# A change to a kernel

A Trainium2 kernel in raw Bass. Each change is traced through the code before it is run; then its result is given, and at the end why.

## The inputs

From the reference program:

~~~python
D_MODEL = 1024
BATCH = 1
SEQ = 256
DEPTH = 2
N_MIXERS = 3
GRID_W = 64
Q_BLOCK = 128
EPS = 1e-6
D_FF = 2816
FFN_RES = 0.5
DIFF_HEAD_DIM = 64
DIFF_HEADS = D_MODEL // (2 * DIFF_HEAD_DIM)
ROPE_THETA = 500000.0
ROPE_DIMS = DIFF_HEAD_DIM // 4
NA_HEAD_DIM = 64
NA_HEADS = D_MODEL // NA_HEAD_DIM
NA_WIN_H = 8
NA_WIN_W = 16
GQA_HEAD_DIM = 64
GQA_Q_HEADS = D_MODEL // GQA_HEAD_DIM
GQA_KV_HEADS = GQA_Q_HEADS // 4
AXIAL_THETA = 10000.0
N_A = len(range(0, DEPTH, N_MIXERS))
N_B = len(range(1, DEPTH, N_MIXERS))
N_C = len(range(2, DEPTH, N_MIXERS))
DEPTH_2 = 1
HEAD_DIM = 64
N_MOBA_HEADS = 8
N_FOX_HEADS = 8
MOBA_WIDTH = N_MOBA_HEADS * HEAD_DIM
FOX_WIDTH = N_FOX_HEADS * HEAD_DIM
MOBA_BLOCK = 256
MOBA_TOPK = 3
Q_CHUNK = 128
ROPE_DIM = HEAD_DIM // 4
D_FF_2 = 11 * D_MODEL // 4
CONV_WIDTH = 3
NORM_EPS = 1e-6
N_BRANCH = 2
NEG_INF = -1e30
IN_SPLITS = (MOBA_WIDTH, MOBA_WIDTH, MOBA_WIDTH, FOX_WIDTH, FOX_WIDTH, FOX_WIDTH, N_FOX_HEADS, N_BRANCH * D_MODEL)
def setup_inputs(seed=0):
    out = dict(first_inputs(seed))
    for name, value in second_inputs(seed + 1).items():
        if name != "x":
            out[name + "_2"] = value
    return out
def setup_inputs(seed=0):
    import zlib
    import numpy as np
    out = dict(_drawn_inputs(seed))
    spreads = {}
    factors = {'attn_norm_g_2': 8.0,
     'b_forget_2': 8.0,
     'b_gate_2': 5.538,
     'moba_q_norm_g_2': 8.0,
     'moba_k_norm_g_2': 8.0,
     'fox_q_norm_g_2': 8.0,
     'fox_k_norm_g_2': 8.0,
     'ffn_norm_g_2': 6.829,
     'ffn_conv_b_2': 8.0}
    for name, (base, spread) in spreads.items():
        noise = np.random.default_rng([zlib.crc32(name.encode()), seed]).standard_normal(out[name].shape)
        drawn = base * np.exp(spread * noise) if base else spread * noise
        out[name] = __import__('jax').numpy.asarray(drawn.astype(out[name].dtype))
    for name, factor in factors.items():
        out[name] = (out[name] * factor).astype(out[name].dtype)
    return out
~~~

## The kernel

This version passes the check below. Parts that the changes do not touch are left out, as marked.

~~~python
from contextlib import ExitStack
import concourse.bass as bass
from concourse import mybir
F32 = mybir.dt.float32
F32R = mybir.dt.float32r
ALU = mybir.AluOpType
ACT = mybir.ActivationFunctionType
AX_X = mybir.AxisListType.X
P = 128
S = 256
NT = S // P
D = 1024
KT = D // P
F = 2816
FC = 256
NCH = F // FC
FT = F // P
RING = 6
DMA2 = 32
UP = KT // 2
# ... lines 21 to 23 left out
GW = 64
GR = S // GW
NAH = 16
# ... lines 27 to 29 left out
SPLIT = (0, 1, 3, 4, 5, 7, 8, 11)
XB = [sum(8 if q in SPLIT else 4 for q in range(r)) for r in range(12)]
C_ID, C_ROPE, C_WIN, C_CAUS, C_TRI, C_FLIP, C_HEAD, C_END = 0, 128, 192, 256, 384, 896, 1024, 1032
B_ATTN, B_FFN, B_SUB, B_CONV, B_END = 0, 8, 16, 17, 17 + 4 * 22
def build(nc, x, norm_g, ffn1_wg, ffn1_wu, ffn1_wd, ffn2_wg, ffn2_wu, ffn2_wd, diff_w_in, diff_w_out,
# ... lines 35 to 39 left out
    with ctx:
# ... lines 41 to 45 left out
        whi = sb("whi", [P, RING, 2, 512], F32R)
        wlo = sb("wlo", [P, RING, 2, 512], F32R)
        h = sb("h", [P, NT, D])
        xhi = sb("xhi", [P, KT, S], F32R)
        xlo = sb("xlo", [P, KT, S], F32R)
        thi = sb("thi", [P, 2, S], F32R)
        tlo = sb("tlo", [P, 2, S], F32R)
# ... lines 53 to 57 left out
        sqa = sb("sqa", [P, D])
        aux = sb("aux", [P, 8192])
        gpost = sb("gpost", [P, D])
        ex = sb("ex", [P, 3, 2, S])
# ... lines 62 to 73 left out
        ssx = sb("ssx", [P, NT])
# ... lines 75 to 95 left out
        ident = cst[:, C_ID:C_ID + P]
# ... lines 97 to 107 left out
        nab = aux[:, :].rearrange("p (t h c) -> p t h c", t=NT, h=NAH)
        gates = aux[:, 0:4096].rearrange("p (t c) -> p t c", t=NT)
# ... lines 110 to 115 stand in the diff
        scratch = nc.dram_tensor("rpb_scratch", (240, 127), F32, kind="Internal").ap()
        s_dma = [sem(f"unit_landed{i}") for i in range(RING)]
        s_hi = sem("hi_done")
        s_lo = sem("lo_done")
        s_used = sem("unit_used")
# ... lines 121 to 124 left out
        s_yt = sem("y_bank_done")
# ... lines 126 to 131 left out
        s_src = sem("xt_source_ready")
        s_tr = sem("xt_transposed")
        s_xh = sem("xt_hi")
        s_xl = sem("xt_lo")
        s_ssx = sem("pre_norm_sum")
# ... lines 137 to 140 left out
        s_hth = sem("hidden_hi")
        s_htl = sem("hidden_lo")
# ... lines 143 to 198 left out
        def bank(b, t=0, w=2):
# ... lines 200 to 202 left out
        def slot(n0):
            return n0 % RING
        def load(sp, n0, it, dsts_srcs):
            s = slot(n0)
            sp.wait_ge(s_lo, n0 + 1 + RING * it)
            for dst, src in dsts_srcs(raw[:, s]):
                sp.dma_start(dst, src).then_inc(s_dma[s], 16)
        def hi(act, n0, it=0):
            if isinstance(it, int) and n0 + RING * it >= N_UNITS:
                return
            s = slot(n0)
            act.wait_ge(s_dma[s], DMA2 * (n0 // RING + 1) + DMA2 * it)
            act.wait_ge(s_used, n0 + 1 + RING * it)
            nc.scalar.copy(whi[:, s], raw[:, s]).then_inc(s_hi, 1)
        def lo(dve, n0, it=0):
            if isinstance(it, int) and n0 + RING * it >= N_UNITS:
                return
            s = slot(n0)
            dve.wait_ge(s_hi, n0 + 1 + RING * it)
            nc.vector.tensor_tensor(wlo[:, s], raw[:, s], whi[:, s].bitcast(F32), ALU.subtract).then_inc(s_lo, 1)
        def mm3(outs, ahi, alo, s, i, start, stop):
            last = None
            for t in range(NT):
# ... lines 226 to 228 left out
                last = nc.tensor.matmul(outs[t], alo[:, c], whi[:, s, i], start=False, stop=stop)
            return last
        def rounded_first(pe, r, ins, s):
            pe.wait_ge(s_xh, XB[r] + 1)
            for i, (k, outs, start) in enumerate(ins):
                for t in range(NT):
                    c = slice(t * P, (t + 1) * P)
                    nc.tensor.matmul(outs[t], xhi[:, k, c], whi[:, s, i], start=start, stop=False)
                    nc.tensor.matmul(outs[t], xhi[:, k, c], wlo[:, s, i], start=False, stop=False)
            pe.wait_ge(s_xl, XB[r] + 1)
            for i, (k, outs, start) in enumerate(ins):
# ... lines 240 to 285 stand in the diff
            for i in range(2):
                k = 2 * j + i
                last = mm3([ps[:, b] for b in banks], xhi[:, k], xlo[:, k], s, i, k == 0, k == KT - 1)
            last.then_inc(s_used, 1)
        def row_unit(pe, n0, it, ahi, alo, base, start, stop, between=None):
            s = slot(n0)
            pe.wait_ge(s_lo, RING + n0 + 1 + RING * it)
            for i in range(2):
                last = mm3([ps[:, base + i], ps[:, base + 2 + i]], ahi, alo, s, i, start, stop)
                if i == 0 and between is not None:
                    between()
            last.then_inc(s_used, 1)
        def last_rows(pe, n0, acts, base, ready=None):
            for u in range(2):
                pe.wait_ge(s_lo, RING + n0 + u + 1)
            for idx, u in ((0, 0), (1, 0), (0, 1), (1, 1), (2, 0), (2, 1), (3, 0), (3, 1)):
                t, i = idx // 2, idx % 2
                c = slice(t * P, (t + 1) * P)
                ahi, alo = acts[u]
                if idx == 0 and u == 1 and ready is not None:
                    pe.wait_ge(*ready)
# ... lines 307 to 309 left out
                last = nc.tensor.matmul(o, alo[:, c], whi[:, w, i], start=False, stop=u == 1)
                if idx == 3:
                    last.then_inc(s_used, 1)
                elif u == 1:
                    last.then_inc(s_yt, 1)
        def y_bank(eng, yt, last, idx):
            if idx < 3:
                eng.wait_ge(s_yt, 3 * (yt - 1) + idx + 1)
            else:
                eng.wait_ge(s_used, used(last))
        def keep_warm(pe, count, out_):
            for _ in range(count):
                nc.tensor.matmul(out_, ident, ident, start=True, stop=True)
        def xt_pe(pe, r, src, reverse=False, base=Z):
            if base == Y:
                pe.wait_ge(s_src, 4 * r)
            for t in range(NT):
                if t:
                    keep_warm(pe, 6, ps[:, base + 3, P:2 * P])
                for k in range(KT):
# ... lines 330 to 333 left out
                    ins = nc.tensor.matmul(o, a, flip, start=True, stop=True) if reverse else nc.tensor.transpose(o, a, ident)
                    if t == NT - 1 and k % 2 == 1:
                        ins.then_inc(s_tr, 1)
        def split_act(act, r, gain, t, b):
            act.wait_ge(s_tr, 4 * r + 2 * t + b + 1)
            for k in range(4):
                ins = nc.scalar.activation(xhi[:, 4 * b + k, t * P:(t + 1) * P], turned(t, 4 * b + k),
                                           ACT.Copy, scale=gain(4 * b + k))
                if k % 2:
                    ins.then_inc(s_xh, 1)
        def split_dve(dve, r, gain, t, b):
            for k in range(4):
                if k % 2 == 0:
                    dve.wait_ge(s_xh, XB[r] + 4 * t + 2 * b + k // 2 + 1)
                c = slice(t * P, (t + 1) * P)
                ins = nc.vector.scalar_tensor_tensor(
                    out=xlo[:, 4 * b + k, c], in0=turned(t, 4 * b + k), scalar=gain(4 * b + k),
                    in1=xhi[:, 4 * b + k, c].bitcast(F32), op0=ALU.mult, op1=ALU.subtract)
                if k % 2:
                    ins.then_inc(s_xl, 1)
        def xt_act(act, r, gain, late=None, base=Z):
            for b in range(4):
                act.wait_ge(s_tr, 4 * r + b + 1)
                if gain is None:
                    ins = nc.scalar.copy(xhi[:, 2 * b:2 * b + 2, :].rearrange("p k c -> p (k c)"), ps[:, base + b])
                else:
                    for i in range(2):
                        ins = nc.scalar.activation(xhi[:, 2 * b + i], ps[:, base + b, i * S:(i + 1) * S], ACT.Copy,
                                                   scale=gain(2 * b + i))
                ins.then_inc(s_xh, 1)
                if b == 1 and late is not None:
                    hi(act, late)
        def xt_dve(dve, r, gain, late=None, base=Z):
            for b in range(4):
                dve.wait_ge(s_xh, XB[r] + b + 1)
                if gain is None:
                    ins = nc.vector.tensor_tensor(xlo[:, 2 * b:2 * b + 2, :].rearrange("p k c -> p (k c)"), ps[:, base + b],
                                                  xhi[:, 2 * b:2 * b + 2, :].rearrange("p k c -> p (k c)").bitcast(F32),
                                                  ALU.subtract)
                else:
                    for i in range(2):
                        ins = nc.vector.scalar_tensor_tensor(
                            out=xlo[:, 2 * b + i], in0=ps[:, base + b, i * S:(i + 1) * S], scalar=gain(2 * b + i),
                            in1=xhi[:, 2 * b + i].bitcast(F32), op0=ALU.mult, op1=ALU.subtract)
                ins.then_inc(s_xl, 1)
                if b in (1, 3) and late is not None:
                    lo(dve, late - (b == 1))
        def gainA(layer, j):
            return lambda k: gA[:, (layer * 6 + j) * KT + k:(layer * 6 + j) * KT + k + 1]
        def gainB(c0):
# ... lines 384 to 393 stand in the diff
            def done(self, ins):
                ins.then_inc(self.s, 1)
                self.n += 1
                self.eng.wait_ge(self.s, self.n)
        def rstd(steps, out_, ss, n, factor=1.0):
            g = 1.0 / (factor * factor)
            w = out_.shape[-1]
            steps.done(nc.gpsimd.tensor_scalar(out_, ss, g / n, EPS * g, ALU.mult, ALU.add))
            return nc.gpsimd.tensor_tensor(out_, out_, nh[:, 0:w], ALU.pow)
# ... lines 403 to 423 stand in the diff
            pool.wait_ge(s_kz, 2 * m + 1)
            nc.gpsimd.memset(kT1[0:HD], 0.0).then_inc(s_kz, 1)
            pool.wait_ge(s_kz, 2 * m + 2)
        def post_pool(pool, steps, q, factor):
            for t in range(NT):
                pool.wait_ge(s_ssy, 4 * q + 2 * t + 2)
# ... lines 430 to 435 stand in the diff
                cols = [slice(0, 512), slice(512, 1024)]
# ... lines 437 to 458 stand in the diff
                        (dst[:, :, FC:2 * FC], wu.rearrange("(k p) f -> p k f", p=P)[:, 2 * j:2 * j + 2, bass.ds(c * FC, FC)])]
# ... lines 460 to 464 left out
        def ffn_sp(sp, n0, wg, wu, wd, gain=None, after=None):
# ... lines 466 to 474 left out
            if gain is not None:
                post_gain(sp, gain)
            for j in range(2):
                down_unit(sp, n0 + 64 + j, 0, wd, (NCH - 1) * FC + j * P)
# ... lines 479 to 485 stand in the diff
            turn(0)
            gate_up(pe, n0 + 4, 0, range(2, UP))
            def body(it, start):
                pe.wait_ge(s_htl, b + 2 * it + 2)
                if early and not start:
                    row_unit(pe, n0 + 8, it, thi[:, 0], tlo[:, 0], Y, start, False, lambda: turn(it + 1))
                else:
                    row_unit(pe, n0 + 8, it, thi[:, 0], tlo[:, 0], Y, start, False)
# ... lines 494 to 499 stand in the diff
            if early:
                keep_warm(pe, 6, ps[:, Z, 0:P])
            pe.wait_ge(s_htl, b + 2 * NCH - 1)
            last_rows(pe, n0 + 64, [(thi[:, j], tlo[:, j]) for j in range(2)], Y, (s_htl, b + 2 * NCH))
        def rows_used(eng, n0, c, j):
# ... lines 505 to 511 stand in the diff
                for j in range(2):
                    for t in range(NT):
# ... lines 514 to 522 stand in the diff
                    nc.scalar.activation(silu[:, t], ps[:, base + t, 0:FC], ACT.Silu, scale=rx[:, t:t + 1]).then_inc(s_si, 1)
# ... lines 524 to 536 stand in the diff
                for j in range(3):
                    hi(act, n0 + RING + 4 + j, it)
                swish(n0 + 7 + RING * it)
# ... lines 540 to 546 stand in the diff
            def gated(c, base=Z):
                for t in range(NT):
                    dve.wait_ge(s_si, 2 * b + 2 * c + t + 1)
                    nc.vector.scalar_tensor_tensor(out=hs[:, t], in0=ps[:, base + t, FC:2 * FC], scalar=rx[:, t:t + 1],
# ... lines 551 to 562 stand in the diff
                for j in range(3):
                    lo(dve, n0 + RING + 4 + j, it)
                gated(it + 1)
# ... lines 566 to 572 stand in the diff
                for j in range(UP):
# ... lines 574 to 586 left out
        def tops_act(act, n0, units=range(UP)):
            for j in units:
                hi(act, n0 + RING + j)
        def tops_dve(dve, n0, units=range(UP)):
            for j in units:
                lo(dve, n0 + RING + j)
        def evac_act(act, m, n0, e, r, order):
            act.wait_ge(s_used, used(n0 + UP * e + 3))
# ... lines 595 to 598 left out
        def evac_dve(dve, m, n0, e, r, order):
            dve.wait_ge(s_used, used(n0 + UP * e + 3))
            if e == 0:
# ... lines 602 to 609 stand in the diff
                    rounded_first(pe, r, [(0, [ps[:, base + i], ps[:, base + 2 + i]], True) for i in range(2)], slot(n0))
# ... lines 611 to 617 stand in the diff
        B2_ORDER = [0, 1, 3, 4, 2, 5]
        TASKS = [(p, t) for t in range(NT) for p in range(8)]
        NTASK = len(TASKS)
        NEX = 3
# ... lines 622 to 628 left out
        def qk_turn(pe, m, kind, which):
            for bk in range(4):
                if which == 1:
                    pe.wait_ge(s_qta, 4 * m + bk + 1)
                for p in (2 * bk, 2 * bk + 1):
                    c0 = qk_cols(kind, p)[which]
                    for t in range(NT):
                        o = ps[:, Y + bk, (p % 2) * S + t * P:(p % 2) * S + (t + 1) * P]
                        a = qkv[:, t, c0:c0 + P]
                        if kind == "na" and which == 0:
                            ins = nc.tensor.matmul(o, a, flip, start=True, stop=True)
                        else:
                            ins = nc.tensor.transpose(o, a, ident)
                ins.then_inc(s_qt, 1)
# ... lines 643 to 687 left out
            def turn(i):
                p, t = TASKS[i]
                if i == 0:
                    pe.wait_ge(s_qa, 6 * m + 6)
                    pe.wait_ge(s_qv, 6 * m + 6)
                    if kind == "b2":
                        pe.wait_ge(s_g, 8)
                if kind == "diff":
                    pe.wait_ge(s_a, b + i + 1)
                else:
                    pe.wait_ge(s_ex, 2 * (b + i + 1))
                if i >= 2:
                    pe.wait_ge(s_ate, b + i - 1)
                for c in range(1 if kind == "diff" else 2):
                    for st in range(keys(kind, t)):
                        ins = nc.tensor.transpose(ps[:, Z + 2 + i % 2, (2 * c + st) * P:(2 * c + st + 1) * P],
                                                  ex[:, i % NEX, c, st * P:(st + 1) * P], ident)
                ins.then_inc(s_at, 1)
# ... lines 706 to 762 left out
        def attn_dve(dve, steps, m, kind, between):
# ... lines 764 to 787 left out
            for i in range(NTASK + 1):
# ... lines 789 to 807 left out
                if i >= 1 and kind == "diff":
# ... lines 809 to 814 left out
                    nc.vector.scalar_tensor_tensor(out=ex[:, j % NEX, 0], in0=ex[:, j % NEX, 1], scalar=wgt[:, 1:2],
                                                   in1=ex[:, j % NEX, 0], op0=ALU.mult, op1=ALU.add).then_inc(s_a, 1)
# ... lines 817 to 828 left out
        def rope_dve(dve, steps, c0, groups):
            tmp = [qT[:, 0:4, :].rearrange("p k c -> p (k c)")[:, 0:groups * 16].rearrange("p (g c) -> p g c", c=16),
                   qT[:, 4:8, :].rearrange("p k c -> p (k c)")[:, 0:groups * 16].rearrange("p (g c) -> p g c", c=16)]
            for t in range(NT):
# ... lines 833 to 839 left out
                last = nc.vector.tensor_tensor(v[:, :, 0:16], tmp[0], tmp[1], ALU.add)
# ... lines 841 to 857 stand in the diff
                pe.wait_ge(s_ug, 2 * c + 2)
                for g in range(2):
                    for j in range(2):
                        for t in range(NT):
                            ins = nc.tensor.transpose(ps[:, Z + 2 + g, j * S + t * P:j * S + (t + 1) * P],
                                                      ug[:, t, g * FC + j * P:g * FC + (j + 1) * P], ident)
                ins.then_inc(s_ut, 1)
            ffn_pe_with(pe, 4, n0, 11, turn, early=True)
        def conv_ffn_act(act):
            n0 = n["f4"]
            def copy_up(last, base=Z):
                act.wait_ge(s_used, used(last))
                for t in range(NT):
                    nc.scalar.activation(ug[:, t], ps[:, base + t], ACT.Copy, scale=rx[:, t:t + 1]).then_inc(s_ug, 1)
# ... lines 872 to 880 left out
            def hidden(c, j):
                act.wait_ge(s_cc, 2 * c + j + 1)
                rows_used(act, n0, c, j)
                nc.scalar.copy(thi[:, j], cv2[:, j]).then_inc(s_hth, 1)
# ... lines 885 to 892 left out
            def body(it):
                for j in range(3):
                    hi(act, n0 + RING + 4 + j, it)
                copy_up(n0 + 7 + RING * it)
                hi(act, n0 + RING + 7, it)
                conv(it + 1)
                for j in range(2):
                    hidden(it + 1, j)
                    hi(act, n0 + RING + 8 + j, it)
            chunks(act, n0, body)
        def conv_ffn_dve(dve, steps):
# ... lines 904 to 921 left out
            def hidden(c, j):
                dve.wait_ge(s_hth, 2 * b + 2 * c + j + 1)
                nc.vector.tensor_tensor(tlo[:, j], cv2[:, j], thi[:, j].bitcast(F32), ALU.subtract).then_inc(s_htl, 1)
# ... lines 925 to 929 left out
            def body(it):
                for j in range(4):
                    lo(dve, n0 + RING + 4 + j, it)
                conv(it + 1)
                for j in range(2):
                    hidden(it + 1, j)
                    lo(dve, n0 + RING + 8 + j, it)
# ... lines 937 to 944 left out
        N_UNITS = at
# ... lines 946 to 950 left out
        def post_gain(sp, q):
# ... lines 952 to 954 left out
            sp.dma_start(gpost[:], norm_g[i, j:j + 1, :].broadcast_to([P, D])).then_inc(s_gp, 16)
        @block.sync
        def _(sp):
            sp.dma_start(cst[:, 0:P], const_pack[:, 0:P]).then_inc(s_cst, 16)
            sp.dma_start(h[:, 0, 0:512], x[0, 0:P, 0:512]).then_inc(s_x[0], 16)
# ... lines 960 to 966 stand in the diff
            post_gain(sp, 1)
            row_sp(sp, n["out0"], diff_w_out[0], D)
            ffn_sp(sp, n["f1"], *ffn_w[1], 2)
            ffn_sp(sp, n["f2"], *ffn_w[2], 3)
# ... lines 971 to 981 left out
            for idx in range(4):
                t, c = idx // 2, slice((idx % 2) * 512, (idx % 2 + 1) * 512)
                sp.wait_ge(s_src, FINAL_SRC - 3 + idx)
# ... lines 985 to 987 left out
        def _(pool):
            steps = Steps(pool, s_p)
            pool.dma_start(rowsB[B_ATTN:B_ATTN + 8], attn_norm_g_2.rearrange("a (k c) -> (a k) c", c=P)).then_inc(s_rowsB, 16)
            pool.dma_start(rowsB[B_FFN:B_FFN + 8], ffn_norm_g_2.rearrange("a (k c) -> (a k) c", c=P)).then_inc(s_rowsB, 16)
# ... lines 992 to 1004 left out
            for r in range(GR):
                t, half = r // 2, r % 2
                for kr in range(GR):
                    src = bass.AP(scratch.tensor, (7 - r + kr) * 127, [[1, GW], [15 * 127, NAH], [1, GW]])
# ... lines 1009 to 1028 left out
            for i in range(NAP):
                t, rows = i // (NAP // NT), NAH * GR * NT // NAP
                pool.wait_ge(s_used, used(n["f1"] + 3 * i))
# ... lines 1032 to 1041 left out
            pool.dma_start(bgate, b_gate_2.rearrange("a b c -> a (b c)").broadcast_to([P, 2 * D])).then_inc(s_aux2, 16)
# ... lines 1043 to 1055 left out
        def _(act):
            act.dma_start(rowsA, norm_g.rearrange("i j (k c) -> (i j k) c", c=P)).then_inc(s_rows, 16)
            act.wait_ge(s_gT, 1)
            nc.scalar.copy(gA[:], ps[:, Y + 2, 0:96]).then_inc(s_gev, 1)
# ... lines 1060 to 1080 stand in the diff
                    evac_act(act, m, n0, e, r, IN_ORDER)
                if m == 0:
# ... lines 1083 to 1087 left out
                def between(i):
                    if i == 2:
                        evac_act(act, m, n0, 5, r, IN_ORDER)
# ... lines 1091 to 1122 stand in the diff
                tops_act(act, n0 + UP * e)
                evac_act(act, 2, n0, e, 6, B2_ORDER)
            act.wait_ge(s_qa, 16)
            act.wait_ge(s_qv, 16)
            for k in range(4):
                if k == 3:
                    act.wait_ge(s_ss, 5)
                nc.scalar.activation(sq4[k], qkv[:, k // 2, (k % 2) * 1536:(k % 2) * 1536 + D],
                                     ACT.Square).then_inc(s_sq, 1)
# ... lines 1132 to 1141 left out
            nc.scalar.copy(cH, ps[:, Y, 0:S]).then_inc(s_fh, 1)
# ... lines 1143 to 1153 left out
            for g in (0, 1):
                nc.scalar.activation(gates[:, :, g * D:(g + 1) * D], gates[:, :, g * D:(g + 1) * D],
                                     ACT.Sigmoid).then_inc(s_sg, 1)
# ... lines 1157 to 1183 stand in the diff
            dve.wait_ge(s_cst2, 16)
            dve.wait_ge(s_rx, 1)
            ffn_dve(dve, 0, n["f0"])
            post_dve(dve, steps, 0, n["f0"] + 65, 1, gainA(0, 2))
# ... lines 1188 to 1211 left out
            steps.done(nc.vector.tensor_tensor(lam[:, 5:6], lam[:, 3:4], lam[:, 2:3], ALU.subtract))
            steps.done(nc.vector.tensor_scalar(lam[:, 4:5], lam[:, 5:6], -LAM_INIT, None, ALU.add))
            dve.wait_ge(s_gev, 2)
            nc.vector.tensor_scalar(gB[:, B_SUB:B_SUB + 1], gB[:, B_SUB:B_SUB + 1], 1.0 - LAM_INIT, None,
# ... lines 1216 to 1222 stand in the diff
            ffn_dve(dve, 1, n["f1"])
            post_dve(dve, steps, 2, n["f1"] + 65, 4, gainA(1, 0))
            dve.wait_ge(s_rx, 4)
            ffn_dve(dve, 2, n["f2"])
            post_dve(dve, steps, 3, n["f2"] + 65, 5, gainA(1, 2))
            between = qkv_dve(1, n["qkv1"], 4, False)
# ... lines 1229 to 1235 stand in the diff
            ffn_dve(dve, 3, n["f3"])
            post_dve(dve, steps, 5, n["f3"] + 65, 8, gainB(B_ATTN))
            n0, ng = n["qkv2"], n["gates"]
            nc.vector.tensor_copy(identr, ident).then_inc(s_idr, 1)
            nc.vector.tensor_copy(causr, caus).then_inc(s_idr, 1)
            dve.wait_ge(s_wfh, 1)
            nc.vector.tensor_tensor(wfx[:, :, 8:16], wf[:], wfx[:, :, 0:8].bitcast(F32), ALU.subtract).then_inc(s_wfl, 1)
# ... lines 1243 to 1255 left out
            def gate_logits(c):
                dve.wait_ge(s_used, used(ng + UP * c + 3))
# ... lines 1258 to 1296 left out
            nc.vector.tensor_tensor(cB[96:128], cH[96:128].bitcast(F32), ps[96:128, Y, 0:S], ALU.subtract).then_inc(s_fcv, 1)
# ... lines 1298 to 1312 left out
            dve.wait_ge(s_used, used(n["bra"] + 3))
# ... lines 1314 to 1318 left out
            for idx in range(4):
                t, c = idx // 2, slice((idx % 2) * 512, (idx % 2 + 1) * 512)
                y_bank(dve, 7, n["brb"] + 3, idx)
                if idx >= 2:
                    dve.wait_ge(s_src, 36 + idx - 1)
                steps.done(nc.vector.tensor_tensor(sqa[:, c], gates[:, t, D + (idx % 2) * 512:D + (idx % 2 + 1) * 512], ps[:, Y + idx], ALU.mult))
                nc.vector.tensor_tensor(osb[:, t, c], osb[:, t, c], sqa[:, c], ALU.add).then_inc(s_src, 1)
# ... lines 1326 to 1334 stand in the diff
            pe.sem_inc(s_used, RING)
            pe.wait_ge(s_cst, 16)
            keep_warm(pe, 5, ps[:, Y + 3, 0:P])
            pe.wait_ge(s_rows, 16)
            nc.tensor.transpose(ps[:, Y + 2, 0:96], rowsA, ident[0:96, 0:96]).then_inc(s_gT, 1)
# ... lines 1340 to 1346 stand in the diff
                    chunk_pe(pe, m, n0, e, range(UP))
                if kind == "diff":
# ... lines 1349 to 1357 left out
                    if i == 2:
                        chunk_pe(pe, m, n0, 5, range(3, UP))
# ... lines 1360 to 1372 stand in the diff
                    pe.wait_ge(s_qa, 17 + c)
                    pe.wait_ge(s_qv, 17 + c)
# ... lines 1375 to 1378 left out
            def forget_logits(t):
                c = slice(t * P, (t + 1) * P)
                o = ps[:, Y, t * 16:t * 16 + 16]
                for k in range(KT):
                    nc.tensor.matmul(o, xhi[:, k, c], wfx[:, k], start=k == 0, stop=False)
                    ins = nc.tensor.matmul(o, xlo[:, k, c], wfx[:, k], start=False, stop=k == KT - 1)
                ins.then_inc(s_fz, 1)
# ... lines 1386 to 1395 left out
            for t in range(NT):
                ins = nc.tensor.matmul(ps[:, Y, 0:S], lf4[:, t], tri[:, t], start=t == 0, stop=t == NT - 1)
            ins.then_inc(s_fc, 1)
# ... lines 1399 to 1410 left out
            xt_pe(pe, 9, o_sb, base=Y)
            proj_pe(pe, n["bra"], 9, 4, Z, 0, early=False)
# ... lines 1413 to 1419 stand in the diff
    c = np.zeros((P, C_END), np.float32)
    c[:, C_ID:C_ID + P] = np.eye(P, dtype=np.float32)
# ... lines 1422 to 1464 left out
~~~

## The check

Each version is built for the chip and then run in the instruction-level simulator with its race detector on. The run must end, and the outputs must be finite and agree with the reference within bounds. A version can fail by a data race, a semaphore race, a deadlock, NaN or inf, wrong values, a read of memory that it has not written, or a refusal by the build. The simulator fills memory that was never written with NaN and refuses most reads of bytes that still belong to an earlier tile.

## Change 1, to the kernel above

~~~diff
--- before.py
+++ after.py
@@ -110,6 +110,8 @@
         bgate = aux[:, 4096:6144]
         head_row = cst[:, C_HEAD:C_HEAD + 8]
         sq4 = [sqa[:]] + [qT[:, 4 * i:4 * i + 4, :].rearrange("p k c -> p (k c)") for i in range(2)] + [sqa[:]]
+        thiB, tloB = xhi[:, KT - 2:KT], xlo[:, KT - 2:KT]
+        junk = ex[:].rearrange("p a b c -> p (a b c)")[:, 0:D]
         pad = qT[0:120, :, :].rearrange("p k c -> p (k c)")[:, 0:254].rearrange("p (a c) -> p a c", a=2)
         ps = ctx.enter_context(nc.psum_tensor("ps", [P, 8, 512], F32))
         Y, Z = 0, 4
@@ -240,46 +242,69 @@
                 for t in range(NT):
                     last = nc.tensor.matmul(outs[t], xlo[:, k, t * P:(t + 1) * P], whi[:, s, i], start=False, stop=False)
             last.then_inc(s_used, 1)
-        def half_unit(pe, n0, r, j, t):
+        def rounded_part(pe, n0, r, j, t):
             s, c, o = slot(n0 + j), slice(t * P, (t + 1) * P), ps[:, Y + t]
             pe.wait_ge(s_hi, n0 + j + 1)
             pe.wait_ge(s_xh, XB[r] + 4 * t + j + 1)
             for i in range(2):
                 nc.tensor.matmul(o, xhi[:, 2 * j + i, c], whi[:, s, i], start=j == 0 and i == 0, stop=False)
+            pe.wait_ge(s_lo, RING + n0 + j + 1)
+            for i in range(2):
+                nc.tensor.matmul(o, xhi[:, 2 * j + i, c], wlo[:, s, i], start=False, stop=False)
+        def rest_part(pe, n0, r, j, t):
+            s, c, o = slot(n0 + j), slice(t * P, (t + 1) * P), ps[:, Y + t]
             pe.wait_ge(s_xl, XB[r] + 4 * t + j + 1)
             for i in range(2):
-                nc.tensor.matmul(o, xlo[:, 2 * j + i, c], whi[:, s, i], start=False, stop=False)
-            pe.wait_ge(s_lo, RING + n0 + j + 1)
-            for i in range(2):
-                last = nc.tensor.matmul(o, xhi[:, 2 * j + i, c], wlo[:, s, i], start=False, stop=j == UP - 1 and i == 1)
-            if t == NT - 1:
-                last.then_inc(s_used, 1)
+                last = nc.tensor.matmul(o, xlo[:, 2 * j + i, c], whi[:, s, i], start=False, stop=j == UP - 1 and i == 1)
+            return last
         def turned(t, k):
             return ps[:, Z + k // 2, (k % 2) * S + t * P:(k % 2) * S + (t + 1) * P]
-        def turn_half(pe, r, src, t, b):
+        def turn_half(pe, r, t, b):
             if r == 0:
                 pe.wait_ge(s_x[2 if t else b], 16)
             else:
                 pe.wait_ge(s_src, 4 * (r - 1) + 2 * t + b + 1)
+            if t:
+                pe.wait_ge(s_xl, XB[r] + 2 * b + 2)
             for k in range(4):
-                ins = nc.tensor.transpose(turned(t, 4 * b + k),
-                                          src[:, t, (4 * b + k) * P:(4 * b + k + 1) * P], ident)
+                ins = nc.tensor.transpose(turned(t, 4 * b + k), h[:, t, (4 * b + k) * P:(4 * b + k + 1) * P], ident)
             ins.then_inc(s_tr, 1)
         def first_chunk(pe, n0, r, mid=None):
-            turn_half(pe, r, h, 0, 0)
-            if r == 0:
-                keep_warm(pe, 8, ps[:, Y + 3, 0:P])
-            half_unit(pe, n0, r, 0, 0)
-            turn_half(pe, r, h, 0, 1)
-            half_unit(pe, n0, r, 1, 0)
-            half_unit(pe, n0, r, 2, 0)
-            turn_half(pe, r, h, 1, 0)
+            rounded_part(pe, n0, r, 0, 0)
+            turn_half(pe, r, 0, 1)
+            for j in range(1, UP):
+                rounded_part(pe, n0, r, j, 0)
+            turn_half(pe, r, 1, 0)
             if mid is not None:
                 mid()
-            half_unit(pe, n0, r, 3, 0)
-            turn_half(pe, r, h, 1, 1)
+            rest_part(pe, n0, r, 0, 0)
+            rest_part(pe, n0, r, 1, 0)
+            turn_half(pe, r, 1, 1)
+            rest_part(pe, n0, r, 2, 0)
+            rest_part(pe, n0, r, 3, 0)
             for j in range(UP):
-                half_unit(pe, n0, r, j, 1)
+                rounded_part(pe, n0, r, j, 1)
+                rest_part(pe, n0, r, j, 1).then_inc(s_used, 1)
+        def held_rows(pe, units, base, r):
+            for t in range(NT):
+                c = slice(t * P, (t + 1) * P)
+                for u, (n0, ahi, alo, ready) in enumerate(units):
+                    if t == 0:
+                        pe.wait_ge(s_lo, RING + n0 + 1)
+                        if ready is not None:
+                            pe.wait_ge(*ready)
+                    elif u == len(units) - 1:
+                        turn_half(pe, r, 0, 0)
+                    s, end = slot(n0), u == len(units) - 1
+                    for i in range(2):
+                        o = ps[:, base + 2 * t + i]
+                        nc.tensor.matmul(o, ahi[:, c], whi[:, s, i], start=False, stop=False)
+                        nc.tensor.matmul(o, ahi[:, c], wlo[:, s, i], start=False, stop=False)
+                        last = nc.tensor.matmul(o, alo[:, c], whi[:, s, i], start=False, stop=end)
+                        if end and (t == 0 or i == 0):
+                            last.then_inc(s_yt, 1)
+                    if t == 1:
+                        last.then_inc(s_used, 1)
         def col_unit(pe, n0, it, j, banks):
             s = slot(n0)
             pe.wait_ge(s_lo, RING + n0 + 1 + RING * it)
@@ -384,10 +409,9 @@
             return lambda k: gB[:, c0 + k:c0 + k + 1]
         def gain_sub(k):
             return gB[:, B_SUB:B_SUB + 1]
-        def pre_act(act, r):
-            for t in range(NT):
-                nc.scalar.activation(sqa[:], h[:, t], ACT.Square, accum_out=ssx[:, t:t + 1]).then_inc(s_ssx, 1)
-                act.wait_ge(s_ssx, 2 * r + t + 1)
+        def pre_act(act, r, t):
+            nc.scalar.activation(junk, h[:, t], ACT.Square, accum_out=ssx[:, t:t + 1]).then_inc(s_ssx, 1)
+            act.wait_ge(s_ssx, 2 * r + t + 1)
         class Steps:
             def __init__(self, eng, s):
                 self.eng, self.s, self.n = eng, s, 0
@@ -403,21 +427,26 @@
         def pre_pool(pool, steps, r):
             pool.wait_ge(s_ssx, 2 * r + 2)
             rstd(steps, rx[:], ssx[:], D).then_inc(s_rx, 1)
-        def post_act(act, q, yt, last, factor, r, gain):
+        def next_act(act, r, gain, q, last):
+            split_act(act, r, gain, 0, 1)
+            pre_act(act, q, 0)
+            for b in range(2):
+                split_act(act, r, gain, 1, b)
+            hi(act, last - 1 + RING)
+            pre_act(act, q, 1)
+            hi(act, last + RING)
+        def post_act(act, q, yt, last, factor, r, gain, nq):
             for idx in range(4):
                 t, i = idx // 2, idx % 2
-                if idx == 3:
+                if idx == 2:
+                    hi(act, last - 2 + RING)
                     split_act(act, r, gain, 0, 0)
                 y_bank(act, yt, last, idx)
                 if idx >= 2:
                     act.wait_ge(s_ssy, 4 * q + idx - 1)
                 nc.scalar.activation(sqa[:, i * 512:(i + 1) * 512], ps[:, Y + idx], ACT.Square,
                                      scale=D ** -0.5 / factor, accum_out=ssy[:, t, i:i + 1]).then_inc(s_ssy, 1)
-            split_act(act, r, gain, 0, 1)
-            hi(act, last - 1 + RING)
-            for b in range(2):
-                split_act(act, r, gain, 1, b)
-            hi(act, last + RING)
+            next_act(act, r, gain, nq, last)
         def zero_pool(pool, m, r):
             pool.wait_ge(s_rx, r + 1)
             nc.gpsimd.memset(kT[HD:P], 0.0).then_inc(s_kz, 1)
@@ -430,6 +459,12 @@
                 steps.done(nc.gpsimd.tensor_scalar(ry[:, t:t + 1], ssy[:, t, 0:1], ssy[:, t, 1:2], EPS / (factor * factor),
                                                    ALU.add, ALU.add))
                 nc.gpsimd.tensor_tensor(ry[:, t:t + 1], ry[:, t:t + 1], nh[:, 0:1], ALU.pow).then_inc(s_ry, 1)
+        def next_dve(dve, r, gain, last):
+            split_dve(dve, r, gain, 0, 1)
+            for b in range(2):
+                split_dve(dve, r, gain, 1, b)
+            for j in range(2):
+                lo(dve, last - 1 + j + RING)
         def post_dve(dve, steps, q, last, r, gain):
             dve.wait_ge(s_gp, 16 * (q + 1))
             for t in range(NT):
@@ -437,22 +472,18 @@
                 for i in range(2):
                     dve.wait_ge(s_ssy, 4 * q + 2 * t + i + 1)
                     steps.done(nc.vector.tensor_tensor(osb[:, t, cols[i]], ps[:, Y + 2 * t + i], gpost[:, cols[i]], ALU.mult))
-                if t:
-                    split_dve(dve, r, gain, 0, 1)
                 dve.wait_ge(s_ry, 2 * q + t + 1)
                 for i in range(2):
                     nc.vector.scalar_tensor_tensor(out=h[:, t, cols[i]], in0=osb[:, t, cols[i]], scalar=ry[:, t:t + 1],
                                                    in1=h[:, t, cols[i]], op0=ALU.mult, op1=ALU.add).then_inc(s_src, 1)
-                split_dve(dve, r, gain, t, 0)
-            split_dve(dve, r, gain, 1, 1)
-            for j in range(2):
-                lo(dve, last - 1 + j + RING)
+                if t == 0:
+                    lo(dve, last - 2 + RING)
+                    split_dve(dve, r, gain, 0, 0)
+            next_dve(dve, r, gain, last)
         def chunks(eng, n0, body):
-            more = n0 + 66 < N_UNITS
-            with eng.Fori(0, NCH - 1 if more else NCH - 2) as it:
+            with eng.Fori(0, NCH - 2) as it:
                 body(it)
-            if not more:
-                body(NCH - 2)
+            body(NCH - 2)
         def gu_unit(sp, n0, it, j, c, wg, wu):
             def parts(dst):
                 return [(dst[:, :, 0:FC], wg.rearrange("(k p) f -> p k f", p=P)[:, 2 * j:2 * j + 2, bass.ds(c * FC, FC)]),
@@ -479,7 +510,7 @@
         def gate_up(pe, n0, it, units=range(UP)):
             for j in units:
                 col_unit(pe, n0 + j, it, j, [Z, Z + 1])
-        def ffn_pe_with(pe, f, n0, r, turn, early=False, mid=None):
+        def ffn_pe_with(pe, f, n0, r, turn, early=False, nr=None, mid=None):
             b = 2 * NCH * f
             first_chunk(pe, n0, r, mid)
             gate_up(pe, n0 + 4, 0, range(2))
@@ -494,6 +525,17 @@
                     turn(it + 1)
                 row_unit(pe, n0 + 9, it, thi[:, 1], tlo[:, 1], Y, False, False)
             body(0, True)
+            if not early:
+                with pe.Fori(1, NCH - 2) as it:
+                    gate_up(pe, n0 + 4, it)
+                    body(it, False)
+                gate_up(pe, n0 + 4, NCH - 2)
+                pe.wait_ge(s_htl, b + 2 * NCH - 2)
+                row_unit(pe, n0 + 8, NCH - 2, thi[:, 0], tlo[:, 0], Y, False, False)
+                turn(NCH - 1)
+                held_rows(pe, [(n0 + 63, thi[:, 1], tlo[:, 1], None)] +
+                          [(n0 + 64 + j, thiB[:, j], tloB[:, j], (s_htl, b + 2 * NCH - 1 + j)) for j in range(2)], Y, nr)
+                return
             with pe.Fori(1, NCH - 1) as it:
                 gate_up(pe, n0 + 4, it)
                 body(it, False)
@@ -505,7 +547,7 @@
             if isinstance(c, int) and c == 0:
                 return
             eng.wait_ge(s_used, used(n0 + 8 + j) - RING + RING * c)
-        def ffn_pe(pe, f, n0, r, mid=None):
+        def ffn_pe(pe, f, n0, r, nr, mid=None):
             b = NCH * f
             def hidden_t(c):
                 pe.wait_ge(s_hc, 2 * b + 2 * c + 2)
@@ -514,9 +556,10 @@
                         ins = nc.tensor.transpose(ps[:, Z + 2 + j, t * P:(t + 1) * P],
                                                   hs[:, t, j * P:(j + 1) * P], ident)
                 ins.then_inc(s_ht, 1)
-            ffn_pe_with(pe, f, n0, r, hidden_t, mid=mid)
+            ffn_pe_with(pe, f, n0, r, hidden_t, nr=nr, mid=mid)
         def ffn_act(act, f, n0, r):
             b = NCH * f
+            LAST = NCH - 1
             def swish(last, base=Z):
                 act.wait_ge(s_used, used(last))
                 for t in range(NT):
@@ -524,13 +567,16 @@
             def hidden(c, j):
                 if j == 0:
                     act.wait_ge(s_ht, b + c + 1)
+                if isinstance(c, int) and c == LAST:
+                    nc.scalar.copy(thiB[:, j], ps[:, Z + 2 + j, 0:S]).then_inc(s_hth, 1)
+                    return
                 rows_used(act, n0, c, j)
                 nc.scalar.copy(thi[:, j], ps[:, Z + 2 + j, 0:S]).then_inc(s_hth, 1)
-            for j in range(3):
-                hi(act, n0 + RING + j)
+            hi(act, n0 + RING)
             act.wait_ge(s_rx, r + 1)
             swish(n0 + 3, Y)
-            hi(act, n0 + RING + 3)
+            for j in range(1, UP):
+                hi(act, n0 + RING + j)
             hidden(0, 0)
             hidden(0, 1)
             def body(it):
@@ -540,7 +586,8 @@
                 hi(act, n0 + RING + 7, it)
                 for j in range(2):
                     hidden(it + 1, j)
-                    hi(act, n0 + RING + 8 + j, it)
+                    if j == 0 or not isinstance(it, int):
+                        hi(act, n0 + RING + 8 + j, it)
             chunks(act, n0, body)
         def ffn_dve(dve, f, n0):
             b = NCH * f
@@ -551,12 +598,16 @@
                                                    in1=silu[:, t], op0=ALU.mult, op1=ALU.mult).then_inc(s_hc, 1)
             def hidden(c, j):
                 dve.wait_ge(s_hth, 2 * b + 2 * c + j + 1)
+                if isinstance(c, int) and c == NCH - 1:
+                    nc.vector.tensor_tensor(tloB[:, j], ps[:, Z + 2 + j, 0:S], thiB[:, j].bitcast(F32),
+                                            ALU.subtract).then_inc(s_htl, 1)
+                    return
                 nc.vector.tensor_tensor(tlo[:, j], ps[:, Z + 2 + j, 0:S], thi[:, j].bitcast(F32),
                                         ALU.subtract).then_inc(s_htl, 1)
-            for j in range(3):
+            lo(dve, n0 + RING)
+            gated(0, Y)
+            for j in range(1, UP):
                 lo(dve, n0 + RING + j)
-            gated(0, Y)
-            lo(dve, n0 + RING + 3)
             hidden(0, 0)
             hidden(0, 1)
             def body(it):
@@ -566,7 +617,8 @@
                 lo(dve, n0 + RING + 7, it)
                 for j in range(2):
                     hidden(it + 1, j)
-                    lo(dve, n0 + RING + 8 + j, it)
+                    if j == 0 or not isinstance(it, int):
+                        lo(dve, n0 + RING + 8 + j, it)
             chunks(dve, n0, body)
         def chunk_sp(sp, n0, w, cols):
             for c, c0 in enumerate(cols):
@@ -602,8 +654,9 @@
                 dve.wait_ge(s_rx, r + 1)
             nc.vector.tensor_scalar(qkv[:, 1, order[e] * 512:(order[e] + 1) * 512], ps[:, chunk_bank(e) + 1],
                                     rx[:, 1:2], None, ALU.mult).then_inc(s_qv, 1)
-        def proj_pe(pe, n0, r, kts, base, first=0, early=True):
-            plain = kts - 2 if early else kts
+        def proj_pe(pe, n0, r, kts, base, first=0, early=True, nr=None):
+            held = 0 if not early else 2 if nr in (None, 11) else 3
+            plain = kts - held
             for j in range(plain):
                 if first + j == 0:
                     pe.wait_ge(s_lo, RING + n0 + 1)
@@ -611,7 +664,9 @@
                     continue
                 pe.wait_ge(s_xl, XB[r] + (first + j) // 2 + 1)
                 row_unit(pe, n0 + j, 0, xhi[:, first + j], xlo[:, first + j], base, j == 0, j == kts - 1)
-            if early:
+            if nr is not None:
+                held_rows(pe, [(n0 + j, xhi[:, j], xlo[:, j], (s_xl, XB[r] + j // 2 + 1)) for j in range(plain, kts)], base, nr)
+            elif early:
                 pe.wait_ge(s_xl, XB[r] + (first + kts - 1) // 2 + 1)
                 last_rows(pe, n0 + plain, [(xhi[:, first + j], xlo[:, first + j]) for j in (plain, plain + 1)], base)
         IN_ORDER = [0, 1, 2, 3, 4, 5]
@@ -841,17 +896,11 @@
                 if t == 0:
                     steps.done(last)
             last.then_inc(s_qr, 1)
-        def add_dve(dve, yt, last, split=lambda t, b: None):
+        def add_dve(dve, yt, last):
             for idx in range(4):
-                if idx == 2:
-                    split(0, 0)
-                if idx == 3:
-                    split(0, 1)
                 c = slice((idx % 2) * 512, (idx % 2 + 1) * 512)
                 y_bank(dve, yt, last, idx)
                 nc.vector.tensor_tensor(h[:, idx // 2, c], h[:, idx // 2, c], ps[:, Y + idx], ALU.add).then_inc(s_src, 1)
-            for b in range(2):
-                split(1, b)
         def conv_ffn_pe(pe):
             n0 = n["f4"]
             def turn(c):
@@ -960,7 +1009,7 @@
             def load_x(j):
                 if j == 0:
                     sp.dma_start(h[:, 0, 512:D], x[0, 0:P, 512:D]).then_inc(s_x[1], 16)
-                if j == 2:
+                if j == 3:
                     sp.dma_start(h[:, 1], x[0, P:S, :]).then_inc(s_x[2], 16)
             ffn_sp(sp, n["f0"], *ffn_w[0], 0, load_x)
             chunk_sp(sp, n["qkv0"], diff_w_in[0], [512 * c for c in range(6)])
@@ -1060,21 +1109,22 @@
             act.wait_ge(s_gev, 1)
             split_act(act, 0, gainA(0, 0), 0, 0)
             hi(act, 0)
+            hi(act, 1)
             split_act(act, 0, gainA(0, 0), 0, 1)
-            hi(act, 1)
             hi(act, 2)
+            hi(act, 3)
             split_act(act, 0, gainA(0, 0), 1, 0)
-            hi(act, 3)
             split_act(act, 0, gainA(0, 0), 1, 1)
             act.wait_ge(s_gT, 2)
             nc.scalar.copy(gB[:], ps[:, Y + 2, P:P + B_END]).then_inc(s_gev, 1)
             for s in s_x:
                 act.wait_ge(s, 16)
-            pre_act(act, 0)
-            for i in range(4, RING):
-                hi(act, i)
+            hi(act, 4)
+            for t in range(NT):
+                pre_act(act, 0, t)
+            hi(act, 5)
             ffn_act(act, 0, n["f0"], 0)
-            post_act(act, 0, 1, n["f0"] + 65, 0.5, 1, gainA(0, 2))
+            post_act(act, 0, 1, n["f0"] + 65, 0.5, 1, gainA(0, 2), 1)
             def qkv_act(m, n0, r):
                 for e in range(5):
                     tops_act(act, n0 + UP * e)
@@ -1091,32 +1141,26 @@
                     if i == 4:
                         tops_act(act, n0 + UP * 5, range(3, UP))
                 return between
-            pre_act(act, 1)
             act.wait_ge(s_lsum, 1)
             nc.scalar.activation(lam[:, 2:4], lam[:, 0:2], ACT.Exp).then_inc(s_lexp, 1)
             attn_act(act, 0, "diff", qkv_act(0, n["qkv0"], 1))
             act.wait_ge(s_sub, 1)
             xt_act(act, 2, gain_sub)
-            for j in range(6):
+            for j in range(5):
                 hi(act, n["out0"] + RING + j)
-            post_act(act, 1, 2, n["out0"] + 7, 1.0, 3, gainA(0, 4))
-            pre_act(act, 2)
+            post_act(act, 1, 2, n["out0"] + 7, 1.0, 3, gainA(0, 4), 2)
             ffn_act(act, 1, n["f1"], 2)
-            post_act(act, 2, 3, n["f1"] + 65, 0.5, 4, gainA(1, 0))
-            pre_act(act, 3)
+            post_act(act, 2, 3, n["f1"] + 65, 0.5, 4, gainA(1, 0), 3)
             ffn_act(act, 2, n["f2"], 3)
-            post_act(act, 3, 4, n["f2"] + 65, 0.5, 5, gainA(1, 2))
-            pre_act(act, 4)
+            post_act(act, 3, 4, n["f2"] + 65, 0.5, 5, gainA(1, 2), 4)
             attn_act(act, 1, "na", qkv_act(1, n["qkv1"], 4))
             xt_act(act, 6, None)
-            for j in range(6):
+            for j in range(5):
                 hi(act, n["out1"] + RING + j)
-            post_act(act, 4, 5, n["out1"] + 7, 1.0, 7, gainA(1, 4))
-            pre_act(act, 5)
+            post_act(act, 4, 5, n["out1"] + 7, 1.0, 7, gainA(1, 4), 5)
             ffn_act(act, 3, n["f3"], 5)
-            post_act(act, 5, 6, n["f3"] + 65, 0.5, 8, gainB(B_ATTN))
+            post_act(act, 5, 6, n["f3"] + 65, 0.5, 8, gainB(B_ATTN), 6)
             n0, ng = n["qkv2"], n["gates"]
-            pre_act(act, 6)
             act.wait_ge(s_wf, 16)
             nc.scalar.copy(wfx[:, :, 0:8], wf[:]).then_inc(s_wfh, 1)
             for e in range(4):
@@ -1157,27 +1201,24 @@
             for j in range(7):
                 hi(act, n["bra"] + RING + j)
             xt_act(act, 10, None, n["brb"] + RING + 3)
-            for j in range(7):
+            for j in range(6):
                 hi(act, n["out2"] + RING + j)
-            for t in range(NT):
-                for b in range(2):
-                    split_act(act, 11, gainB(B_FFN), t, b)
-            hi(act, n["out2"] + RING + 7)
-            pre_act(act, 7)
+            split_act(act, 11, gainB(B_FFN), 0, 0)
+            next_act(act, 11, gainB(B_FFN), 7, n["out2"] + 7)
             conv_ffn_act(act)
         @block.vector
         def _(dve):
             steps = Steps(dve, s_v)
             dve.sem_inc(s_lo, RING)
             dve.wait_ge(s_gev, 1)
+            lo(dve, 0)
             split_dve(dve, 0, gainA(0, 0), 0, 0)
-            lo(dve, 0)
+            lo(dve, 1)
             split_dve(dve, 0, gainA(0, 0), 0, 1)
-            lo(dve, 1)
             lo(dve, 2)
-            split_dve(dve, 0, gainA(0, 0), 1, 0)
             lo(dve, 3)
-            split_dve(dve, 0, gainA(0, 0), 1, 1)
+            for b in range(2):
+                split_dve(dve, 0, gainA(0, 0), 1, b)
             for i in range(4, RING):
                 lo(dve, i)
             dve.wait_ge(s_cst, 16)
@@ -1216,7 +1257,7 @@
                                     ALU.mult).then_inc(s_sub, 1)
             attn_dve(dve, steps, 0, "diff", qkv_dve(0, n["qkv0"], 1, True))
             xt_dve(dve, 2, gain_sub)
-            for j in range(6):
+            for j in range(5):
                 lo(dve, n["out0"] + RING + j)
             post_dve(dve, steps, 1, n["out0"] + 7, 3, gainA(0, 4))
             dve.wait_ge(s_rx, 3)
@@ -1229,7 +1270,7 @@
             dve.wait_ge(s_nar, NAP)
             attn_dve(dve, steps, 1, "na", between)
             xt_dve(dve, 6, None)
-            for j in range(6):
+            for j in range(5):
                 lo(dve, n["out1"] + RING + j)
             post_dve(dve, steps, 4, n["out1"] + 7, 7, gainA(1, 4))
             dve.wait_ge(s_rx, 6)
@@ -1326,9 +1367,9 @@
             xt_dve(dve, 10, None, n["brb"] + RING + 3)
             for j in range(6):
                 lo(dve, n["out2"] + RING + j)
-            add_dve(dve, 8, n["out2"] + 7, lambda t, b: split_dve(dve, 11, gainB(B_FFN), t, b))
-            for j in (6, 7):
-                lo(dve, n["out2"] + RING + j)
+            add_dve(dve, 8, n["out2"] + 7)
+            split_dve(dve, 11, gainB(B_FFN), 0, 0)
+            next_dve(dve, 11, gainB(B_FFN), n["out2"] + 7)
             conv_ffn_dve(dve, steps)
         @block.tensor
         def _(pe):
@@ -1340,7 +1381,9 @@
             def turn_rows():
                 pe.wait_ge(s_rowsB, 80)
                 nc.tensor.transpose(ps[:, Y + 2, P:P + B_END], rowsB, ident[0:B_END, 0:B_END]).then_inc(s_gT, 1)
-            ffn_pe(pe, 0, n["f0"], 0, turn_rows)
+            turn_half(pe, 0, 0, 0)
+            keep_warm(pe, 8, ps[:, Y + 3, 0:P])
+            ffn_pe(pe, 0, n["f0"], 0, 1, turn_rows)
             def qkv_pe(m, n0, r, kind):
                 first_chunk(pe, n0, r)
                 for e in range(1, 5):
@@ -1360,13 +1403,13 @@
                 return between
             attn_pe(pe, 0, "diff", qkv_pe(0, n["qkv0"], 1, "diff"))
             xt_pe(pe, 2, o_sb)
-            proj_pe(pe, n["out0"], 2, 8, Y)
-            ffn_pe(pe, 1, n["f1"], 3)
-            ffn_pe(pe, 2, n["f2"], 4)
+            proj_pe(pe, n["out0"], 2, 8, Y, nr=3)
+            ffn_pe(pe, 1, n["f1"], 3, 4)
+            ffn_pe(pe, 2, n["f2"], 4, 5)
             attn_pe(pe, 1, "na", qkv_pe(1, n["qkv1"], 5, "na"))
             xt_pe(pe, 6, o_sb, reverse=True)
-            proj_pe(pe, n["out1"], 6, 8, Y)
-            ffn_pe(pe, 3, n["f3"], 7)
+            proj_pe(pe, n["out1"], 6, 8, Y, nr=7)
+            ffn_pe(pe, 3, n["f3"], 7, 8)
             n0, ng = n["qkv2"], n["gates"]
             def gate_pe(c, units):
                 if c < 2:
@@ -1413,7 +1456,7 @@
             pe.wait_ge(s_xl, XB[9] + 4)
             proj_pe(pe, n["brb"], 9, 4, Y, 4)
             xt_pe(pe, 10, osb)
-            proj_pe(pe, n["out2"], 10, 8, Y)
+            proj_pe(pe, n["out2"], 10, 8, Y, nr=11)
             conv_ffn_pe(pe)
 def constants():
     import numpy as np
~~~

### Trace

1. Hunks in order.
- Names: `thiB`/`tloB` = `xhi`/`xlo[:, 6:8]`; `junk` = the first 1024 of 1536 fp32 of `ex`.
- PE: `half_unit` splits into `rounded_part`/`rest_part`; `turn_half` gains an `s_xl` wait for t=1; `first_chunk` loses `turn_half(0,0)`; new `held_rows` (banks Y..Y+3, `s_yt`, `s_used`).
- ACT/DVE: `pre_act` per t into `junk`; `next_act`, `next_dve`; reordered `post_act`, `post_dve`.
- `chunks`: `Fori(0, 9)` plus `body(9)`. `ffn_pe_with`: iteration 9 peeled. `ffn_act`/`ffn_dve`: last chunk goes to `thiB`/`tloB`, one `hi`/`lo` skipped.
- `proj_pe`: 3 or 2 held units. `add_dve`: no split callback.
- Callers: `load_x` j 2→3, startup order, `range(6)`→`range(5)`, `nr` arguments.

2. Unit numbering. FFN row units of chunk 9 are n0+62 and n0+63; chunk 10's gate units are n0+58..61 and its down units n0+64, 65. In `body(9)`, ACT does `hi` on n0+64, 65, 66, then 67, then 68 (j=0), and skips 69. `post_act` does `hi(act, last - 2 + RING)` = 69; `next_act` does 70 and 71. The next stage starts at n0+66, so it finds six units converted, and `ffn_act` continues at n0'+6. DVE does 69 after the t=0 update, then 70 and 71. For out0/out1, `range(5)` gives 0..4, then 5, 6, 7. For out2, `range(6)` then 6, 7. No gap or repeat.

3. `held_rows` counts. For the end unit, `s_yt` rises at (t0,i0), (t0,i1), (t1,i0): three, as `y_bank` expects with `3 * (yt - 1)`. Bank idx 3 is signalled by `s_used`, raised once per unit at t=1, in unit order. The (t1,i1) matmul carries only `s_used`. Counts agree.

4. Does `turn_half(pe, r, 0, 0)` inside `held_rows` close a cycle? It waits for `s_src` 4(r-1)+1. In the stages fed by `post_dve`, DVE raises that after reading Y and Y+1 and after `s_ry`, at r=11 `add_dve` raises it after reading Y; these need only t=0 matmuls, already issued. ACT, before `y_bank` idx 2, waits `s_used` for last-2 and then `s_tr` 4r+1. Unit last-2 is the first of three held units, so its t=1 matmuls and increment precede the turn. With two held units (r=11), `post_act` does not run, and unit last-2 is a plain unit, finished before `held_rows`. DVE's `split_dve(0,0)` needs ACT's `s_xh`, which precedes ACT's idx 2 wait. No cycle.

5. Does the early turn overwrite a live PSUM bank? It writes Z and Z+1. In an FFN these held chunk 10's gate/up, whose readers finish before `s_hc`, which PE's `turn(10)` awaits. Chunk 10's transposes sit in Z+2 and Z+3; `turn_half(0,1)` writes there only after `held_rows` waited `s_htl` b+21 and b+22. In a projection the Z readers finish by `s_xl` XB+4, awaited by the last held unit. Closed.

6. `thiB` over `xhi[:, 6:8]`: who still reads it? ACT waits `s_ht` b+11, raised by transposes issued after all gate matmuls of chunk 10. The Trainium skill's TensorE page states matmuls complete in program order, so those reads are over. Readers of the new bytes are the `held_rows` matmuls and DVE's `hidden`, whose read for `tloB` `held_rows` awaits by `s_htl`. The next overwrite, `split_act(0,1)` on k=4..7, waits `s_tr` 4r+2, from a transpose after all of `held_rows`. The early `split_act(0,0)` touches only k=0..3. In projections, held units are 5..7 or 6..7, also clear. `tloB` follows by `s_hth` and `s_xl`.

7. Chunk 9's second row unit has ready `None`. Its `thi[:, 1]` needs `s_htl` b+20, and the peeled code says `pe.wait_ge(s_htl, b + 2 * NCH - 2)`, which is b+20. After f0, f1 and f2, the next FFN's `hidden(0, j)` writes `thi` after `s_ht`, behind these matmuls. Closed for these.

8. First chunk. `rounded_part(3, 0)` needs `hi` of n0'+3 = last+4 = last-2+RING, done before `split_act(0,0)`, and its `lo`, done before `split_dve(0,0)`. `turn_half(1,0)` waits `s_xl` XB+2, from `split_dve(0,0)`, and `s_src` for t=1; neither needs later PE work. `turn_half(1,1)` waits XB+4 from `split_dve(0,1)`, which needs only `turn_half(0,1)`, already issued. `s_used` rises four times, in order.

9. Bank use in the splits: ACT raises `s_xh` per pair of k, one pair per bank, so DVE reads Z while ACT reads Z+1. PE rewrites Z for t=1 only after DVE finished t=0, by the added wait. `rounded_part(0,0)` starts bank Y after `s_xh` XB+1, which follows the reads of Y by both engines. The PSUM page says `first_mm` clears the written bits of a whole bank; each accumulation group here, in Y and Y+1, owns its full 512-column bank, so no other group is lost.

10. `junk`: ACT waits `s_ssx` after each write. Attention's PE reads of `ex` precede the `xt_pe` transposes on the in-order PE, and ACT waits on their `s_tr`; for DVE's writes PE awaited `s_a` in the `diff` attention and `s_ex` in the `na` one. Other aliases of `ex`, if any, are in omitted lines. `pre_act(q, 0)` reads h tile 0 after `s_tr` 4r+2, behind both `s_src` halves; tile 1 after 4r+4. Indices 0..7 keep two `s_ssx` increments each.

11. `rx`: Pool rewrites it only after `s_ssx` 2r+2, behind `s_src`, which DVE raises after its last gated read; ACT's `swish` precedes those on its own queue, linked through `s_si`. Closed for FFNs; the attention readers finish before the output projection.

12. FFN start: DVE does `lo(n0+6)`, then `gated(0, Y)`; PE does units n0+4 and n0+5, then `turn(0)`, then needs n0+6 and n0+7. Unit n0+7's `hi` follows `swish`, which needs only `used(n0+3)` and `s_rx`. No cycle. `hidden(0)` follows.

13. Startup. PE's first part needs `hi(0)`, `lo(0)` and `s_xh` 1: ACT does `split(0,0)`, `hi(0)`, `hi(1)`; DVE does `lo(0)` first. Parts 1..3 need `hi` up to 3, issued before `split(1,0)`, and `lo` 1..3, issued before `split_dve(1,*)`. `mid` waits only the row DMAs. `load_x` j==3 needs the loader to call `after(3)`; that loop is omitted, though a chunk has units j=0..3.

14. Projections: `nr=11` gives held 2, plain 6; `nr=3, 7` give 3 and 5; `brb` has `nr=None`, so held 2 and `last_rows` as before. Ready values XB+3, XB+4, XB+4 fit j=5..7. r=11 waits `s_src` 41, the first of `add_dve`, after 40. Each `first_chunk` (r=0,1,3,4,5,7,8,11) has exactly one earlier `turn_half(0,0)`.

15. Forecast: no fault appears. The riskiest access is the last hidden chunk in `xhi[:, 6:8]` while the next stage's split is already running; it is closed by `split_act(act, r, gain, 0, 1)` waiting for a transpose that PE issues after `held_rows`. The remaining risk lies in the omitted aliases of `ex` and the `after` loop.

Verdict before the run: it passes the check (chance of passing: 80 in 100).

### Result

The version passed the check. It also gave the right result on a Trainium2 chip.

## Why change 1 passed

A near version failed with a data race:

~~~text
PsumBankConflict: PSUM bank conflict (core 0): PE WRITE(ps) and the earlier DVE READ(ps) both use PSUM bank 6, partitions 0-31, and nothing orders them: the earlier instruction is DVE instruction #144 and engine PE is only synchronized with DVE instructions through #142.
[cut]
~~~

From that version to this one:

~~~diff
--- before.py
+++ after.py
@@ -265,4 +265,6 @@
             else:
                 pe.wait_ge(s_src, 4 * (r - 1) + 2 * t + b + 1)
+            if t:
+                pe.wait_ge(s_xl, XB[r] + 2 * b + 2)
             for k in range(4):
                 ins = nc.tensor.transpose(turned(t, 4 * b + k), h[:, t, (4 * b + k) * P:(4 * b + k + 1) * P], ident)
~~~

The easiest break is the second turn into Z+2 and Z+3. `turn_half(pe, r, 1, 1)` writes `turned(1, 4..7)`, banks 6 and 7, while DVE's `split_dve(dve, r, gain, 0, 1)` reads `turned(0, 4..7)` in the same banks. In `first_chunk` PE reaches that turn after `rest_part` 0 and 1, which prove only `s_xl` XB[r]+2, the first half. Its `s_src` wait, 4(r-1)+4, is met by DVE's last update of `h`, which `post_dve` issues before that split.

The added `pe.wait_ge(s_xl, XB[r] + 2 * b + 2)` gives XB[r]+4 for b=1, raised by the last read of bank 7, so both banks are free.

The near version lacks those two lines and fails on bank 6, a PE write against a DVE read. Likely #144 is a `split_dve` read of k=4 or 5, and #142 the `h` update behind `s_src`; the message names neither. At r=0 the unit waits cover it: DVE issues `lo(dve, 2)` and `lo(dve, 3)` after `split_dve(dve, 0, gainA(0, 0), 0, 1)`, and PE waits for them. For stages fed by `post_dve`, b=0 is covered by `s_src` 4(r-1)+3, raised after `split_dve(dve, r, gain, 0, 0)`.

The rule comes from the message; the Trainium skill's PSUM page likewise calls such overlap a hardware error.

The trace in hindsight. The forecast was right. Step 9 decided it: "PE rewrites Z for t=1 only after DVE finished t=0, by the added wait" is the ordering whose loss the near version shows. Step 8 supplied the other half, that XB+4 needs only `turn_half(0,1)`, already issued, so the wait closes no cycle. Step 6 names the wrong semaphore for `tloB`: the held matmuls wait for `s_htl`, and the overwriting `split_dve(dve, r, gain, 0, 1)` waits for `s_xh`, not `s_xl`. Step 15 ranked the reuse of `xhi[:, 6:8]` as riskiest; that access is ordered as step 6 says, while the demonstrated fault lies in step 9's banks. Steps 10 and 13 rested partly on left-out lines, the aliases of `ex` and the loop that calls `after`; the passing run settles both for this version.

To carry over. When a change lets PE turn a second row tile into PSUM banks before the rest of the first tile's work, check that PE waits for the last read of those banks by each reader, directly or through another reader's wait (here DVE's split waits for ACT's `s_xh`), for each half separately; a wait on the source tensor's update does not cover reads that the same engine issues after it.
